# A change to a kernel

A Trainium2 kernel in raw Bass. Each change is traced through the code before it is run; then its result is given, and at the end why.

## The inputs

From the reference program:

~~~python
D_MODEL = 1024
BATCH = 1
SEQ = 1024
DEPTH = 1
DEC_BATCH = 8
DEC_SEQ = 4
PAST_LEN = 512
PAGE_SIZE = 128
NSA_HEADS = 8
NSA_KV_HEADS = 2
NSA_GROUP = NSA_HEADS // NSA_KV_HEADS
NSA_HEAD_DIM = 64
NSA_WIDTH = NSA_HEADS * NSA_HEAD_DIM
NSA_KV_WIDTH = NSA_KV_HEADS * NSA_HEAD_DIM
CMP_BLOCK = 32
CMP_STRIDE = 16
CMP_HIDDEN = 2 * NSA_HEAD_DIM
SEL_BLOCK = 64
SEL_TOPN = 16
WINDOW = 512
GLA_HEADS = 4
GLA_KEY_WIDTH = D_MODEL // 2
GLA_VAL_WIDTH = D_MODEL
GLA_DK = GLA_KEY_WIDTH // GLA_HEADS
GLA_DV = GLA_VAL_WIDTH // GLA_HEADS
GLA_GATE_RANK = 16
GLA_GATE_TAU = 16.0
GLA_CHUNK = 32
Q_BLOCK = 128
NORM_EPS = 1e-6
NEG_INF = -1e30
TINY = 1e-30
FORCE_BONUS = 1e4
IN_SIZES = (NSA_WIDTH, 6 * NSA_KV_WIDTH, 3 * NSA_HEADS, NSA_WIDTH, GLA_KEY_WIDTH, GLA_KEY_WIDTH, GLA_VAL_WIDTH, GLA_GATE_RANK, GLA_VAL_WIDTH, 2 * D_MODEL)
D_IN = NSA_WIDTH * 2 + 6 * NSA_KV_WIDTH + 3 * NSA_HEADS + 2 * GLA_KEY_WIDTH + 2 * GLA_VAL_WIDTH + GLA_GATE_RANK + 2 * D_MODEL
~~~

The reference program's inputs, by name, type and shape:

~~~text
x_prompt: float32 [1, 1024, 1024]
x_sample: float32 [8, 4, 1024]
cache_k_cmp: float32 [1, 40, 128, 2, 64]
cache_v_cmp: float32 [1, 40, 128, 2, 64]
cache_k_slc: float32 [1, 40, 128, 2, 64]
cache_v_slc: float32 [1, 40, 128, 2, 64]
cache_k_win: float32 [1, 8, 512, 2, 64]
cache_v_win: float32 [1, 8, 512, 2, 64]
state_gla: float32 [1, 8, 4, 128, 256]
page_table: int32 [8, 4]
norm_g: float32 [1, 1024]
w_in: float32 [1, 1024, 6952]
phi_k_pe: float32 [1, 32, 64]
phi_k_w1: float32 [1, 2048, 128]
phi_k_w2: float32 [1, 128, 64]
phi_v_pe: float32 [1, 32, 64]
phi_v_w1: float32 [1, 2048, 128]
phi_v_w2: float32 [1, 128, 64]
gla_alpha_up: float32 [1, 16, 512]
gla_alpha_b: float32 [1, 512]
gla_norm_g: float32 [1, 256]
w_branch_a: float32 [1, 512, 1024]
w_branch_b: float32 [1, 1024, 1024]
w_out: float32 [1, 1024, 1024]
final_norm_g: float32 [1024]
~~~

## The kernel

This version passes the check below. Parts that the changes do not touch are left out, as marked.

~~~python
from contextlib import ExitStack
import concourse.bass as bass
from concourse import mybir
F32 = mybir.dt.float32
FR = mybir.dt.float32r
I32 = mybir.dt.int32
ALU = mybir.AluOpType
ACT = mybir.ActivationFunctionType
AX = mybir.AxisListType.X
P = 128
D = 1024
KT = D // P
SEQ = 1024
PT = SEQ // P
DB, DS = 8, 4
ST = DB * DS
TILES = PT + 1
TOK = SEQ + ST
NF = TOK // 3
PAST, PAGE, NPAGES, NPOOL = 512, 128, 4, 40
H, G, R, HD = 8, 2, 4, 64
CB, CS = 32, 16
NCP = (SEQ - CB) // CS + 1
NCS = (PAST + DS - CB) // CS + 1
WIN = 512
GH, DK, DV = 4, 128, 256
RANK, TAU = 16, 16.0
CH = 32
EPS, BIG, TINY = 1e-6, 1e30, 1e-30
C_Q, C_KV, C_GATE, C_ZA = 0, 512, 1280, 1304
# ... lines 31 to 36 left out
def hybrid_step(nc, a, outs):
# ... lines 38 to 47 left out
    def sem(name):
        if name not in sem_names:
            sem_names[name] = spare.pop() if spare else ctx.enter_context(
                nc.semaphore(name if stage == 0 else f"{name}_{stage}"))
        return sem_names[name]
# ... lines 53 to 59 left out
    def at(name, shape, offset, dt=F32):
        return nc.alloc_sbuf_tensor_at(name, shape, dt, offset=SB0 + offset)
    def linker(eng, name):
        s = sem(name)
        def link(ins):
            link_count[name] = link_count.get(name, 0) + 1
            ins.then_inc(s, 1)
            eng.wait_ge(s, link_count[name])
        return link
    with ctx:
        ps = ctx.enter_context(nc.psum_tensor("ps", [P, 8, 512], F32))
        ident = at("ident", [P, P], 0)
        tri = at("tri", [P, P], 512)
        small = at("small", [P, 256], 1024)
# ... lines 74 to 80 left out
        hH, hL = (tuple(x[:, n, :, :] for n in range(3)) for x in (hH_all, hL_all))
        RING = HH + 67584
        raw = at("w_raw", [P, 2, KT * P], RING)
        wH = at("wH", [P, 2, KT * P], RING + 12288, FR)
        wL = at("wL", [P, 2, KT * P], RING + 20480, FR)
        REST = RING + 28672
        o_spill = nc.dram_tensor("o_spill", [P, R, SEQ], F32, kind="Internal").ap()
        gate_spill = nc.dram_tensor("gate_spill", [DB, H, DS, 3], F32, kind="Internal").ap()
        orow_spill = nc.dram_tensor("orow_spill", [DB, H, DS, HD], F32, kind="Internal").ap()
        NP = 44
        p_spill = nc.dram_tensor("p_spill", [NP, P, TOK], F32, kind="Internal").ap()
        slope = small[:, 0:8]
        ab_col = small[:, 8:12]
        gn_col = small[:, 12:14]
        ssq = small[:, 16:25]
        rstd = small[:, 32:41]
        qs_col = small[:, 41:45]
        grow = small[:, 48:54].rearrange("p (q c) -> p q c", q=2)
# ... lines 99 to 104 stand in the diff
        t_row, b_row, sl_row, m0, m1, hf = (zcol[:, c:c + 1] for c in range(3, 9))
        bcols = zcol[:, 16:48]
        NB = 4
        NK = PAST + ST
        out_count = {}
        def store(eng, dst, src, name="stored"):
            out_count[name] = out_count.get(name, 0) + 1
            return eng.dma_start(dst, src).then_inc(sem(name), 16)
        def banks(set_, m=P):
            return ps[0:m, 3 * set_:3 * set_ + 3, 0:NF]
        def thirds(x):
            return tuple(x[:, :, NF * n:NF * n + NF] for n in range(3))
        def pieces(t):
            c, end, found = P * t, P * t + rows_of(t), []
            while c < end:
                w = min(end, NF * (c // NF) + NF) - c
# ... lines 121 to 133 left out
        tiles = [Tile("key", j, w_cols(w_in, C_KV + P * c)) for j, c in enumerate((0, 1, 2, 4, 3, 5))]
# ... lines 135 to 138 left out
        FIRST = len(tiles)
# ... lines 140 to 150 left out
        for kind, i in late:
# ... lines 152 to 159 left out
        class Ring:
            def __init__(self, tiles, raw, wH, wL, nraw, whole, of=""):
                self.tiles, self.raw, self.wH, self.wL, self.nraw, self.whole, self.of = tiles, raw, wH, wL, nraw, whole, of
            def load(self, eng, c):
                if c >= self.nraw:
                    eng.wait_ge(sem(f"{self.of}w_low"), c - self.nraw + 1)
                self.start(eng, c)
            def start(self, eng, c):
                t = self.tiles[c]
                view = self.raw[:, c % self.nraw, 0:t.kt * t.m].rearrange("p (k c) -> p k c", c=t.m)
                for rows, col, n, src in t.parts:
                    eng.dma_start(view[rows, :, col:col + n], src).then_inc(sem(f"{self.of}w_loaded{c % self.nraw}"), 16)
            def loaded(self, eng, c):
                eng.wait_ge(sem(f"{self.of}w_loaded{c % self.nraw}"),
                            16 * sum(len(t.parts) for t in self.tiles[c % self.nraw:c + 1:self.nraw]))
            def high(self, act, c):
                self.loaded(act, c)
                if c >= 2:
                    self.tile_done(act, c - 2)
                    act.wait_ge(sem(f"{self.of}w_low"), c - 1)
                n = self.tiles[c].kt * self.tiles[c].m
                nc.scalar.activation(self.wH[:, c % 2, 0:n], self.raw[:, c % self.nraw, 0:n], ACT.Copy)\
                    .then_inc(sem(f"{self.of}w_high"), 1)
            def low(self, dve, c):
                dve.wait_ge(sem(f"{self.of}w_high"), c + 1)
                if c >= 2:
                    self.tile_done(dve, c - 2)
                n = self.tiles[c].kt * self.tiles[c].m
                nc.vector.tensor_tensor(self.wL[:, c % 2, 0:n], self.raw[:, c % self.nraw, 0:n],
                                        self.wH[:, c % 2, 0:n].bitcast(F32), ALU.subtract).then_inc(sem(f"{self.of}w_low"), 1)
            def tile_done(self, eng, c):
                if c < self.whole:
# ... lines 192 to 197 stand in the diff
                    for i, (w, x) in enumerate(((self.wH, xH), (self.wH, xL), (self.wL, xH))):
                        mm = nc.tensor.matmul(ps[0:t.m, bank, 0:NF], w[:, c % 2, t.m * k:t.m * k + t.m],
                                              x[n][:, k, :], start=(k == 0 and i == 0),
                                              stop=(k == t.kt - 1 and i == 2))
                return mm
        ring = Ring(tiles, raw, wH, wL, 2, FIRST)
        qT = at("qT", [P, R, TOK], REST)
        kT = at("kT", [P, 2, TOK], REST + 16896)
        vtok = at("vtok", [P, TILES, 256], REST + 25344)
        kcT = at("kcT", [P, 2, TOK], REST + 34560)
        vT = at("vT", [P, 2, TOK], REST + 43008)
        x_all = at("x_all", [P, TILES, D], REST + 51456)
# ... lines 210 to 217 stand in the diff
        vc = at("vc", [P, P], REST + 83648)
        kcs = at("kcs", [P, DB, NCS], REST + 84160)
        vcs = at("vcs", [NCS, DB, P], REST + 85152)
        def fm_tile(j):
            return (kcT[:, 0, :], kcT[:, 1, :], kT[:, 0, :], kT[:, 1, :], vT[:, 0, :], vT[:, 1, :])[j]
        def gather_cmp(pool, n):
            if n >= NPG:
                pool.wait_ge(sem("pT_done"), n - NPG + 1)
            src = a[("cache_k_cmp", "cache_v_cmp")[n // DB]].rearrange("o n (s j) g d -> (o n s) (j g d)", j=4)
            pool.indirect_dma_start(pages[:, n % NPG, :], None, src,
                                    bass.IndirectOffsetOnAxis(ap=idx[:, n % DB:n % DB + 1], axis=0))\
                .then_inc(sem(f"page_loaded{n % NPG}"), 16)
        w1 = at("w1", [P, 16, P], REST + 43008)
        w1L = at("w1L", [P, 16, P], REST + 43008, FR)
        w1H = [at("w1Ha", [P, 8, P], RING + 8192, FR), at("w1Hb", [P, 8, P], REST + 96288, FR)]
# ... lines 233 to 237 left out
        def w1_high(act, kv):
            act.wait_ge(sem("w1_loaded"), 16 * (kv + 1))
            for j in range(2):
                nc.scalar.activation(w1H[j][:, :, :], w1[:, 8 * j:8 * j + 8, :], ACT.Copy).then_inc(sem("w1_high"), 1)
        def bias_rows(dve, link, kv):
# ... lines 243 to 245 left out
            for s in range(16):
                col = pe2[:, kv, s:s + 1]
                if s == 0:
                    ins = nc.vector.tensor_scalar(bsumw[:, :], w1[:, s, :], col, None, ALU.mult)
                else:
                    ins = nc.vector.scalar_tensor_tensor(out=bsumw[:, :], in0=w1[:, s, :], scalar=col, in1=bsumw[:, :],
                                                         op0=ALU.mult, op1=ALU.add)
                link(ins)
            dve.sem_inc(sem("bias_rows"), 1)
# ... lines 255 to 280 left out
        def tiles_by(u):
            c, n, t, bank = unit_of(u)
# ... lines 283 to 291 left out
        def pe_units(pe, count=1):
            for u in units("pe", count):
                c, n, t, bank = unit_of(u)
                if n == t.thirds[0]:
                    pe.wait_ge(sem("w_low"), c + 1)
# ... lines 297 to 300 left out
                ring.products(c, n, bank, hH, hL).then_inc(sem("u_done"), 1)
        def act_units(act, count=1, weights=True):
            for u in units("act", count):
                c, n, t, bank = unit_of(u)
# ... lines 305 to 307 left out
                nc.scalar.activation(stg[:, u % NSTG, :], ps[:, bank, 0:NF], func,
                                     scale=DK ** -0.5 if t.kind == "gq" else 1.0).then_inc(sem("f_act"), 1)
                if weights:
                    rounded_weights(act, u)
        def dve_units(dve, count=1, weights=True):
            for u in units("dve", count):
                c, n, t, bank = unit_of(u)
                if t.kind in ("za", "zb"):
                    dve.wait_ge(sem("f_act"), u + 1)
                    z, x = stg[:, u % NSTG, :], ps[:, bank, 0:NF]
                    if t.kind == "za":
                        ins = nc.vector.tensor_tensor(z, x, z, ALU.mult)
                    else:
                        ins = nc.vector.scalar_tensor_tensor(out=z, in0=x, scalar=gn_col[:, t.i % 2:t.i % 2 + 1], in1=z,
                                                             op0=ALU.mult, op1=ALU.mult)
                    ins.then_inc(sem("f_dve"), 1)
                if weights:
                    weight_rests(dve, u)
        def sp_units(sp, count=1):
            for u in units("sp", count):
                c, n, t, bank = unit_of(u)
                if n == t.thirds[0] and c + 3 < NT:
                    ring.load(sp, c + 3)
# ... lines 331 to 339 stand in the diff
        block = joined.enter_context(nc.Block())
        @block.tensor
        def _(pe):
# ... lines 343 to 355 stand in the diff
                if c >= 2:
                    pe.wait_ge(sem("t_act"), c - 1)
                for n in range(3):
                    mm = ring.products(c, n, 3 * (c % 2) + n, hH, hL)
                    if n < 2:
# ... lines 361 to 388 stand in the diff
                n = rows_of(t)
                if t == 0:
                    pe.wait_ge(sem("t_act"), NKEY)
                if t >= 1:
                    pe.wait_ge(sem("ktok_copied"), t)
                    pe.wait_ge(sem("v_copied"), t)
                for j in range(6):
                    mm = nc.tensor.transpose(ps[0:n, 6 + j // 4, P * (j % 4):P * (j % 4) + P],
                                             fm_tile(j)[:, P * t:P * t + n], ident[:, :])
                mm.then_inc(sem("tok_done"), 1)
            def turn_gates():
                for t in range(TILES):
                    n = rows_of(t)
                    mm = nc.tensor.transpose(ps[0:n, 7, 24 * t:24 * t + 24], gaT[0:24, P * t:P * t + n],
                                             ident[0:24, 0:24])
# ... lines 404 to 406 left out
            for c in range(2, FIRST):
                tile(c)
            pe.wait_ge(sem("t_act"), FIRST - 1)
            pe_units(pe)
            pe.wait_ge(sem("t_act"), FIRST)
            turn_gates()
            pe.wait_ge(sem("ga_low"), 1)
            pe_units(pe, 8)
# ... lines 415 to 420 stand in the diff
            pool.affine_select(out=ident[:, :], in_=ident[:, :], compare_op=ALU.not_equal, fill=1.0,
# ... lines 422 to 438 stand in the diff
            pool.wait_ge(sem("slopes"), H)
            for g in range(G):
                for r in range(R):
                    pool.memset(qs_col[HD * g:HD * g + HD, r:r + 1], -HD ** -0.5 / slope_of(r, g))\
                        .then_inc(sem("qscales"), 1)
                pool.wait_ge(sem("qscales"), R * (g + 1))
            for q in range(4):
                pool.iota(pbase[32 * q:32 * q + 32, :], pattern=[[0, 1]], base=0,
# ... lines 447 to 452 stand in the diff
                gather_cmp(pool, n)
# ... lines 454 to 506 stand in the diff
                rr = slice(32 * q, 32 * q + 32)
                link(nc.vector.tensor_scalar(
                    idx[rr, :], pt_all[rr, :].rearrange("p (b g) -> p b g", g=NPAGES)[:, :, q],
                    32, None, ALU.mult))
                link(nc.vector.tensor_tensor(idx[rr, :], idx[rr, :], pbase[rr, :].to_broadcast([32, DB]), ALU.add))
            dve.sem_inc(sem("idx_ready"), 1)
            for c in range(FIRST):
                for t in keys_turned(c):
# ... lines 515 to 517 left out
                ring.low(dve, c + 2)
# ... lines 519 to 523 left out
            dve.wait_ge(sem("vectors"), 16 * 6)
# ... lines 525 to 529 left out
        @block.scalar
        def _(act):
            def squares(i):
                for t in range(*norm_groups[i]):
                    n = rows_of(t)
                    act.wait_ge(sem(f"x_loaded{t}"), 16)
                    if t >= 1:
                        act.wait_ge(sem("squares"), t)
                    nc.scalar.activation(junk1[0:n, 0:D], x_all[0:n, t, :], ACT.Square,
# ... lines 539 to 581 stand in the diff
                for t in keys_turned(c):
                    n = rows_of(t)
                    act.wait_ge(sem("tok_done"), t + 1)
                    nc.scalar.activation(vtok[0:n, t, :], ps[0:n, 7, 0:256], ACT.Copy).then_inc(sem("v_copied"), 1)
                ring.high(act, c + 2)
                t = tiles[c]
                act.wait_ge(sem("f_done"), c + 1)
                if t.kind == "ga":
                    nc.scalar.activation(split3(gS[64:80, :]), ps[64:80, 3 * (c % 2):3 * (c % 2) + 3, 0:NF], ACT.Copy)\
                        .then_inc(sem("ga_high"), 1)
                    nc.scalar.activation(split3(gaT[:, :]), banks(c % 2, 32), ACT.Copy).then_inc(sem("t_act"), 1)
                    continue
                if t.kind == "q":
                    dst, scale = qT[:, t.i, :], qs_col[:, t.i:t.i + 1]
                else:
                    dst, scale = fm_tile(t.i), 1.0
                nc.scalar.activation(split3(dst), banks(c % 2, t.m), ACT.Copy, scale=scale).then_inc(sem("t_act"), 1)
# ... lines 599 to 602 left out
            nc.scalar.activation(gate[0:ST, PT, :], ps[0:ST, 7, 24 * PT:24 * PT + 24], ACT.Sigmoid)\
                .then_inc(sem("gate_ready"), 1)
            act_units(act, 4)
            w1_high(act, 0)
            act_units(act, 4)
        @block.sync
        def _(sp):
            def load_x(t):
                src = a["x_prompt"][0, P * t:P * t + P, :] if t < PT else \
# ... lines 612 to 618 stand in the diff
            load_x(3)
            load_x(4)
            ring.load(sp, 1)
            for t in range(5, TILES):
                load_x(t)
            ring.load(sp, 2)
            def store_tokens():
                for j, (pd, sd) in enumerate(((p_kc, s_kc), (p_vc, s_vc), (p_ks, s_ks), (p_kw, s_kw),
                                              (p_vs, s_vs), (p_vw, s_vw))):
                    src, col = (ktok, P * j) if j < 4 else (vtok, P * (j - 4))
                    win = j in (3, 5)
                    t0 = PT - WIN // P if win else 0
                    name = "ktok_stored" if j < 4 else "stored"
                    store(sp, pd[0, 0].rearrange("(t p) g d -> p t (g d)", p=P), src[:, t0:PT, col:col + P], name)
# ... lines 633 to 644 left out
            sp.wait_ge(sem("ktok_copied"), TILES)
            sp.wait_ge(sem("v_copied"), TILES)
# ... lines 647 to 650 left out
        NX, ROW = 4 + G * NB, 33
        xH = at("xH", [P, NX, 8 * ROW], REST + 51200, FR)
        xr = at("xr0", [P, NX, 8 * ROW], REST + 63872)
        xL = at("xL", [P, NX, 8 * ROW], REST + 63872, FR)
# ... lines 655 to 662 left out
        def _(pe):
# ... lines 664 to 675 left out
            def hidden(st):
                kv, half = divmod(st, 2)
# ... lines 678 to 684 left out
                for s in range(16):
                    wH, wL = w1H[s // 8][:, s % 8, :], w1L[:, s, :]
# ... lines 687 to 739 left out
        def _(pool):
# ... lines 741 to 747 left out
            pool.sem_inc(sem("z_iota"), 1)
            pool.wait_ge(sem("gate_done"), 1)
            link(nc.gpsimd.memset(gS[0:64, :].bitcast(F32), 0.0))
            pool.sem_inc(sem("gS_zero2"), 1)
# ... lines 752 to 761 left out
        def page_of(copy, eng, par, n, name):
            eng.wait_ge(sem("pT_done"), n + 1)
            for g in range(G):
                ins = copy(xr[HD * par:HD * par + HD, 4 + NB * g + n % NB, :].rearrange(
# ... lines 766 to 768 left out
            ins.then_inc(sem("cX_" + name), 1)
# ... lines 770 to 774 left out
        def _(dve):
# ... lines 776 to 786 left out
            def kX_low(kv):
                dve.wait_ge(sem("kX_high"), kv + 1)
                for i in range(2):
                    ins = nc.vector.tensor_tensor(key_part(xL, i), key_part(xr, i), key_part(xH, i).bitcast(F32), ALU.subtract)
                ins.then_inc(sem("kX_low"), 1)
            def silu(st):
                kv, half = divmod(st, 2)
# ... lines 794 to 838 left out
            for g in range(G):
                rows = slice(HD * g, HD * g + HD)
                for r in range(R):
                    ins = nc.vector.tensor_scalar(kc[rows, r, g, 0:NCP], ps[rows, 1, 0:NCP], slope_of(r, g), None,
                                                  ALU.mult)
                ins.then_inc(sem("c2_copied"), 1)
# ... lines 845 to 863 left out
        def _(act):
            copy = lambda dst, src: nc.scalar.activation(dst, src, ACT.Copy)
            def batches(st):
                if st >= 1:
                    act.wait_ge(sem("hid_done"), st)
                for n in range(NB * st, NB * st + NB):
                    page_of(copy, act, 1, n, "act")
                    if n % 2 == 1:
                        act.wait_ge(sem("cX_dve"), n + 1)
                        act.wait_ge(sem("cX_act"), n + 1)
                        copy(pair(xH, n // 2), pair(xr, n // 2)).then_inc(sem("cX_high"), 1)
                        act_units(act, weights=(st > 0))
            def kX_high(kv):
                act.wait_ge(sem("kX_raw"), 8 * (kv + 1))
                for i in range(2):
                    ins = copy(key_part(xH, i), key_part(xr, i))
                ins.then_inc(sem("kX_high"), 1)
            def activations(st):
                kv, half = divmod(st, 2)
# ... lines 883 to 889 left out
                for src, c0, n in spans:
                    for i, func in enumerate((ACT.Identity, ACT.Sigmoid)):
                        dst = hid[:, i, c0:c0 + NCP] if n == 1 else \
                            hid[:, i, c0:c0 + NSH].rearrange("p (b c) -> p b c", b=NB)
                        nc.scalar.activation(dst, src, func, bias=cbias[:, kv:kv + 1]).then_inc(sem("hid_read"), 1)
# ... lines 895 to 914 left out
            nc.scalar.activation(gS[0:16, :], gS[64:80, :].bitcast(F32), ACT.Copy).then_inc(sem("gS_ready"), 1)
# ... lines 916 to 1027 left out
        kt = [at("kt0", [P, TOK], 107712), at("kt1", [P, TOK], 48320)]
# ... lines 1029 to 1036 left out
        S = at("S", [P, 3, DV], 146112)
# ... lines 1038 to 1107 left out
        def wo_high(act, j):
            act.wait_ge(wo_sem(j), 16 if j in (5, 6) else 16 * min(j + 1, 6))
            nc.scalar.activation(woH[j // 4][:, :, P * (j % 4):P * (j % 4) + P],
                                 wo_raw(j).rearrange("p (k c) -> p k c", c=P), ACT.Copy).then_inc(sem("wo_high"), 1)
# ... lines 1112 to 1153 left out
        def diagonal_products(h, t):
            i, bank, c0 = h % 2, t // 4, P * (t % 4)
# ... lines 1156 to 1178 left out
        def decay_gate(pe, h, n):
            nc.tensor.matmul(ps[:, gate_bank(h, n), 0:NF], aupS[0:112, DK * h:DK * h + DK],
                             gS[0:112, NF * n:NF * n + NF], start=True, stop=True).then_inc(sem("g_done"), 1)
        def turn_v(pe, h, p):
            bank, j = value_bank(h, p), turned_tile(h, p)
# ... lines 1184 to 1238 left out
        def later_queries(link, h):
# ... lines 1240 to 1242 left out
            scaled(Q2[i][:, :, :].unsqueeze(2), qd[i], h, 3, d[:, :, 9:10]).then_inc(sem("elem_done"), 1)
        def tail_sums(link, h):
# ... lines 1245 to 1247 left out
            tt(seqs_of(kt[i]), seqs_of(ki[i]), ends.to_broadcast([P, DB, DS]), ALU.mult).then_inc(sem("tails_ready"), 1)
# ... lines 1249 to 1251 left out
        def gate_out(act, h, n):
# ... lines 1253 to 1257 left out
            nc.scalar.activation(zl[:, NF * n:NF * n + NF], ps[:, gate_bank(h, n), 0:NF], ACT.Identity,
                                 bias=ab_col[:, h:h + 1]).then_inc(sem("zl_part" if n < 2 else "zl_copied"), 1)
# ... lines 1260 to 1267 left out
        def log_above(act, h):
            act.wait_ge(sem("act_link"), h + 1)
            nc.scalar.activation(ls_of(h), ls_of(h), ACT.Ln, bias=1.0).then_inc(sem("log1p_ready"), 1)
# ... lines 1271 to 1273 left out
        def exps(act, h):
# ... lines 1275 to 1281 left out
            nc.scalar.activation(eb_of(h)[:, :], bsum_of(h), ACT.Exp, scale=1.0 / TAU).then_inc(sem("from_act"), 1)
            nc.scalar.activation(e1_of(h), bsum_of(h), ACT.Exp, scale=-1.0 / TAU).then_inc(sem("from_act"), 1)
        def turned(act, h, p):
            bank, j = value_bank(h, p), turned_tile(h, p)
# ... lines 1286 to 1288 left out
            if j < 4:
                ins = nc.scalar.activation(vh[h % 2][:, 2 * j:2 * j + 2, :],
                                           ps[:, bank, :].rearrange("p (t c) -> p t c", t=2), ACT.Copy)
            else:
                ins = nc.scalar.activation(vh[h % 2][:, PT, :], ps[:, bank, 0:DV], ACT.Copy)
            ins.then_inc(sem("gv_copied"), 1)
# ... lines 1295 to 1374 left out
        def _(pe):
# ... lines 1376 to 1410 left out
            def scores(m):
# ... lines 1412 to 1418 left out
                bank = 4 if upper(m) else 0
# ... lines 1420 to 1480 left out
            def turn_probs(u):
                pe.wait_ge(sem("z_probs"), u + 1)
                if ZU[u][1] == 2:
                    nc.tensor.transpose(ps[0:NCS, 3, 0:P], zPc[:, ZU[u][0], :], ident[:, :]).then_inc(sem("zPT_done"), 1)
# ... lines 1485 to 1487 left out
                nc.tensor.transpose(ps[0:ST, 3, 3 * P:4 * P], zS[:, PAST:NK], ident[:, :]).then_inc(sem("zPa_done"), 1)
            def turn_rest():
                nc.tensor.transpose(ps[:, 3, 0:P], zS[:, 3 * P:4 * P], ident[:, :]).then_inc(sem("zPT_done"), 1)
# ... lines 1491 to 1582 left out
        def _(pool):
# ... lines 1584 to 1599 left out
            pool.sem_inc(sem("Qb_zero"), 1)
# ... lines 1601 to 1609 left out
            def first_biases():
# ... lines 1611 to 1625 left out
                pool.sem_inc(sem("z_bias"), 1)
            def reset_of(x):
# ... lines 1628 to 1630 left out
                pool.sem_inc(sem("g_reset"), 1)
# ... lines 1632 to 1652 left out
            pool.sem_inc(sem("g_masks"), 1)
# ... lines 1654 to 1658 left out
            pool.sem_inc(sem("g_masks"), 1)
            pool.wait_ge(sem("av_done"), ncut)
            link(nc.gpsimd.memset(decs[1][:, :, :], 1.0))
            pool.sem_inc(sem("g_masks"), 1)
            reset_of(resets[2])
        @block.vector
        def _(dve):
# ... lines 1666 to 1669 left out
            def cmp_score(i):
# ... lines 1671 to 1675 left out
                nc.vector.tensor_tensor(t, ps[:, i % 2, :], cdist[:, i % 2, :], ALU.add).then_inc(sem("cmp_scored"), 1)
# ... lines 1677 to 1740 left out
            def scale(n):
# ... lines 1742 to 1751 left out
            def drain(j):
# ... lines 1753 to 1757 left out
                nc.vector.tensor_tensor(o, o, ps[:, 6 + j % 2, :], ALU.add).then_inc(sem("o_added"), 1)
# ... lines 1759 to 1785 left out
            def copy_probs(u):
# ... lines 1787 to 1794 left out
                nc.vector.tensor_copy(zPT[0:ST, 4, :], ps[0:ST, 3, 3 * P:4 * P]).then_inc(sem("zPa_copied"), 1)
# ... lines 1796 to 1913 left out
        def _(act):
            copy = lambda dst, src: nc.scalar.activation(dst, src, ACT.Copy)
            def cmp_exp(i):
# ... lines 1917 to 1919 left out
                nc.scalar.activation(cE[:, i % 2, :], cD[:, i % 2, :], ACT.Exp, scale=-1.0).then_inc(sem("cmp_exp"), 1)
# ... lines 1921 to 2023 left out
        def _(sp):
# ... lines 2025 to 2028 left out
            for b in range(DB):
                sp.dma_start(gate_spill[b].rearrange("x t c -> t c x"),
                             gate[DS * b:DS * b + DS, PT, :].rearrange("t (c x) -> t c x", c=3),
                             allow_slow_non_contiguous=True).then_inc(sem("gate_spilled"), 16)
            for r in range(R - 1):
                if r == 1:
                    sp.wait_ge(sem("gate_spilled"), 16 * DB)
# ... lines 2036 to 2073 left out
            sp.dma_start(orow_spill[NB:DB].rearrange("b x t d -> (b x t) d"), orow[:, 1, :]).then_inc(sem("orow_spilled"), 16)
# ... lines 2075 to 2079 left out
        def _(pe):
            def core(h):
                i = h % 2
                last = h + 1 == GH
                if h >= 1:
# ... lines 2085 to 2089 left out
                    pe.wait_ge(sem("sS_ready"), DB * h)
# ... lines 2091 to 2117 left out
                if last:
                    pe.wait_ge(sem("oN_loaded"), 32 * DB)
# ... lines 2120 to 2190 left out
            def tile(c):
# ... lines 2192 to 2195 left out
                xH, xL = (thirds(x) for x in ((oH, oL) if t.kind == "wa" else (ogH, ogL)))
# ... lines 2197 to 2213 left out
            pe.wait_ge(sem("sS_ready"), DB * GH)
# ... lines 2215 to 2258 left out
        def _(pool):
# ... lines 2260 to 2267 left out
            def normed(h):
                pool.wait_ge(sem("g_rstd"), 1 if h + 1 < GH else 2)
                for t in range(PT):
                    nc.gpsimd.tensor_scalar(ogv[:, t, h, :], ogv[:, t, h, :], grv[:, t, h:h + 1], None, ALU.mult)\
                        .then_inc(sem("og_normed"), 1)
# ... lines 2273 to 2281 left out
            nc.gpsimd.memset(mixS[:, :, 2 * ST:3 * ST].bitcast(F32), 0.0).then_inc(sem("mixS_ready"), 1)
            for f in range(KT):
                pool.wait_ge(sem("mix_low"), f + 1)
                nc.gpsimd.tensor_copy(mixS[:, f, 0:ST], mixL[f][:, SEQ:TOK].bitcast(F32)).then_inc(sem("mixS_ready"), 1)
        @block.vector
        def _(dve):
            link = linker(dve, "dve_link")
            def masked(h, j):
# ... lines 2290 to 2292 left out
                tt(AT[:, 512 * j:512 * j + 512].rearrange("p (t i) -> p t i", t=4),
                   ps[:, j, :].rearrange("p (t i) -> p t i", t=4),
                   tri[:, :].unsqueeze(1).to_broadcast([P, 4, P]), ALU.mult).then_inc(sem("at_copied"), 1)
            def state(h, t):
# ... lines 2297 to 2301 left out
                if t >= 1:
# ... lines 2303 to 2306 left out
                    ins = nc.vector.scalar_tensor_tensor(out=dst, in0=S[:, t % 3, :], scalar=decs[h % 2][:, t, 10:11],
                                                         in1=u, op0=ALU.mult, op1=ALU.add)
                else:
                    ins = nc.vector.tensor_copy(dst, u)
                ins.then_inc(sem("S_ready"), 1)
            def sample(h):
# ... lines 2313 to 2315 left out
                tt(ATs[:, :], ps[0:ST, 3, 2 * P:2 * P + ST], tris[:, :], ALU.mult).then_inc(sem("sA_ready"), 1)
            def sample_states(h):
                dve.wait_ge(sem("su_done"), h + 1)
                for b in range(DB):
                    s = state_of(h)[:, b, :]
                    nc.vector.scalar_tensor_tensor(out=s, in0=s,
                                                   scalar=ebs_of(h)[:, DS * b + DS - 1:DS * b + DS],
                                                   in1=ps[:, (3, 4, 5, 7)[b % 4], DV * (b // 4):DV * (b // 4) + DV],
                                                   op0=ALU.mult, op1=ALU.add).then_inc(sem("sS_ready"), 1)
            def variance(i):
                part = norm_parts[i]
                link(nc.vector.tensor_scalar(part(grv), part(gsv), 1.0 / DV, EPS, ALU.mult, ALU.add))
                dve.sem_inc(sem("g_var"), 1)
            def inverse_sd(i):
                part = norm_parts[i]
# ... lines 2331 to 2501 left out
        def _(act):
            squares = 0
# ... lines 2504 to 2518 left out
            def sd(i):
                part = norm_parts[i]
# ... lines 2521 to 2576 left out
            for h in range(GH):
                nc.scalar.activation(ogv[0:ST, PT, h, :], ogv[0:ST, PT, h, :], ACT.Copy,
                                     scale=grv[0:ST, PT, h:h + 1]).then_inc(sem("sample_normed"), 1)
# ... lines 2580 to 2752 left out
~~~

## The check

Each version is built for the chip and then run in the instruction-level simulator with its race detector on. The run must end, and the outputs must be finite and agree with the reference within bounds. A version can fail by a data race, a semaphore race, a deadlock, NaN or inf, wrong values, a read of memory that it has not written, or a refusal by the build. The simulator fills memory that was never written with NaN and refuses most reads of bytes that still belong to an earlier tile. The race detector takes semaphore waits and drains, with what follows from them, as order. Queue order serves between TensorE's matmuls and transposes, except in the row-tile case below; on another engine it does not order a compute instruction's write after an earlier compute instruction's read, whatever the distance. It also counts as data races, when nothing orders them, two engines on one PSUM bank and 32-partition quadrant, reads included; two matmuls from different row tiles of one tiling mode into one bank and quadrant; and two Pool instructions in which different Q7 cores both read or both write the same 16 partitions, the cores being counted from each operand's start partition. A wait on an engine's compute instruction covers its earlier compute instructions. Most reads of SBUF or PSUM bytes last written under another tensor's name are refused, padding included.

## Change 1, to the kernel above

~~~diff
--- before.py
+++ after.py
@@ -99,6 +99,7 @@
         pe2 = small[:, 64:96].rearrange("p (v s) -> p v s", v=2)
         pt_all = small[:, 128:160].bitcast(I32)
         pbase = small[:, 160:161].bitcast(I32)
+        eps_col = small[:, 57:58]
         zcb = small[:, 161:192]
         zcol = small[:, 192:256]
         pi, hi, si = (zcol[:, c:c + 1].bitcast(I32) for c in (0, 1, 2))
@@ -192,6 +193,14 @@
                     eng.wait_ge(sem(f"{self.of}f_done"), c + 1)
                 else:
                     eng.wait_ge(sem("u_done"), sum(len(t.thirds) for t in self.tiles[self.whole:c + 1]))
+            def products_of(self, kind, c, n, bank, xH, xL, start, stop):
+                t = self.tiles[c]
+                w = self.wL if kind == "rest of w" else self.wH
+                x = xL if kind == "rest of x" else xH
+                for k in range(t.kt):
+                    mm = nc.tensor.matmul(ps[0:t.m, bank, 0:NF], w[:, c % 2, t.m * k:t.m * k + t.m], x[n][:, k, :],
+                                          start=start and k == 0, stop=stop and k == t.kt - 1)
+                return mm
             def products(self, c, n, bank, xH, xL, k0=0, k1=KT):
                 t = self.tiles[c]
                 for k in range(k0, min(k1, t.kt)):
@@ -210,8 +219,8 @@
         ktok = at("ktok", [P, TILES, 512], REST + 51456)
         NSTG = 5
         stg = at("stg", [P, NSTG, NF], REST + 89248)
-        ngb = at("ngb", [P, D], REST + 88320)
         junk1 = at("junk1", [P, D], REST + 92416)
+        grow1 = at("grow1", [1, D], REST + 101152)
         NPG = 4
         pages = at("pages", [P, NPG, 512], REST + 101152)
         kc = at("kc", [P, R, G, 64], REST + 81600)
@@ -331,9 +340,13 @@
                 unit_out(sp, u)
                 sp.dma_start(spill_of(t.kind, t.i)[:, NF * n:NF * n + NF], stg[:, u % NSTG, :])\
                     .then_inc(sem(f"p_stored{u % NSTG}"), 16)
-        norm_groups = ((0, 1), (1, 2), (2, 3), (3, 5), (5, 7), (7, TILES))
-        def x_bank(t):
-            return 6 - 2 * (t % 2)
+        norm_groups = tuple((t, t + 1) for t in range(PT - 1)) + ((PT - 1, TILES),)
+        x_bank = (6, 1, 6, 6, 1, 6, 6, 6, 2)
+        nth_turned = {t: n for n, t in enumerate((0, 1, 2, 3, 4, 5, 6, 8, 7), 1)}
+        def xT_of(t):
+            if t == PT:
+                return ps[:, x_bank[t], 0:KT * ST].rearrange("p (k c) -> p k c", c=ST)
+            return ps[:, x_bank[t]:x_bank[t] + 2, :].rearrange("p b (k c) -> p (b k) c", c=P)
         def keys_turned(c):
             return range(TILES)[2 * (c - NKEY):2 * (c - NKEY) + 2] if c >= NKEY else range(0)
         joined = ExitStack()
@@ -343,13 +356,12 @@
             def turn_x(t):
                 n = rows_of(t)
                 pe.wait_ge(sem("xn_ready"), t + 1)
-                if t >= 2:
-                    pe.wait_ge(sem("h_low"), t - 1)
-                b = x_bank(t)
+                if x_needs[t]:
+                    pe.wait_ge(sem("h_low"), x_needs[t])
                 for k in range(KT):
-                    mm = nc.tensor.transpose(ps[:, b + k // 4, P * (k % 4):P * (k % 4) + n],
-                                             x_all[0:n, t, P * k:P * k + P], ident[0:n, 0:n])
+                    mm = nc.tensor.transpose(xT_of(t)[:, k, 0:n], x_all[0:n, t, P * k:P * k + P], ident[0:n, 0:n])
                 mm.then_inc(sem("xT_done"), 1)
+            x_needs = (0, 0, 1, 3, 2, 4, 6, 7, 5)
             def tile(c):
                 if c >= 1:
                     pe.wait_ge(sem("w_low"), c + 1)
@@ -361,28 +373,47 @@
                         for t in keys_turned(c)[n:n + 1]:
                             turn_keys(t)
                 mm.then_inc(sem("f_done"), 1)
+            def spread_g():
+                pe.wait_ge(sem("ng_loaded"), 16)
+                for j in range(2):
+                    mm = nc.tensor.matmul(ps[:, 4 + j, :], tri[0:1, :], grow1[:, 512 * j:512 * j + 512],
+                                          start=True, stop=True)
+                mm.then_inc(sem("ng_spread"), 1)
             def first_tiles():
-                half = KT // 2
+                def part(kind, c, n, start=False, stop=False):
+                    return ring.products_of(kind, c, n, 3 * c + n, hH, hL, start, stop)
+                spread_g()
                 for t in range(3):
                     turn_x(t)
+                pe.wait_ge(sem("w_high"), 1)
+                pe.wait_ge(sem("h_high"), 3)
+                part("high", 0, 0, start=True)
                 pe.wait_ge(sem("w_low"), 1)
+                part("rest of w", 0, 0)
                 pe.wait_ge(sem("h_low"), 3)
-                ring.products(0, 0, 0, hH, hL, 0, half)
+                part("rest of x", 0, 0, stop=True)
                 turn_x(3)
+                pe.wait_ge(sem("w_high"), 2)
+                part("high", 1, 0, start=True)
                 turn_x(4)
-                ring.products(0, 0, 0, hH, hL, half, KT)
+                pe.wait_ge(sem("w_low"), 2)
+                part("rest of w", 1, 0)
                 turn_x(5)
-                pe.wait_ge(sem("w_low"), 2)
-                ring.products(1, 0, 3, hH, hL, 0, half)
+                part("rest of x", 1, 0, stop=True)
+                pe.wait_ge(sem("h_high"), 6)
+                pe.wait_ge(sem("h_low"), 5)
+                part("high", 0, 1, start=True)
+                part("rest of w", 0, 1)
+                pe.wait_ge(sem("h_low"), 6)
                 turn_x(6)
-                ring.products(1, 0, 3, hH, hL, half, KT)
+                part("rest of x", 0, 1, stop=True)
+                pe.wait_ge(sem("xn_ready"), TILES)
+                part("high", 1, 1, start=True)
+                turn_x(8)
+                part("rest of w", 1, 1)
                 turn_x(7)
-                pe.wait_ge(sem("h_low"), 6)
-                ring.products(0, 1, 1, hH, hL, 0, half)
-                turn_x(8)
-                ring.products(0, 1, 1, hH, hL, half, KT)
+                part("rest of x", 1, 1, stop=True)
                 pe.wait_ge(sem("h_low"), TILES)
-                ring.products(1, 1, 4, hH, hL)
                 ring.products(0, 2, 2, hH, hL).then_inc(sem("f_done"), 1)
                 ring.products(1, 2, 5, hH, hL).then_inc(sem("f_done"), 1)
             def turn_keys(t):
@@ -415,6 +446,7 @@
         @block.gpsimd
         def _(pool):
             pool.memset(ssq, 1.0).then_inc(sem("consts"), 1)
+            pool.memset(eps_col, EPS).then_inc(sem("eps_set"), 1)
             for m in (ident, tri):
                 pool.memset(m[:, :], 0.0 if m is ident else 1.0).then_inc(sem("consts0"), 1)
             pool.wait_ge(sem("consts0"), 2)
@@ -422,17 +454,6 @@
                                base=0, pattern=[[-1, P]], channel_multiplier=1).then_inc(sem("consts"), 1)
             pool.affine_select(out=tri[:, :], in_=tri[:, :], compare_op=ALU.is_ge, fill=0.0,
                                base=0, pattern=[[1, P]], channel_multiplier=-1).then_inc(sem("consts"), 1)
-            pool.dma_start(ab_col, a["gla_alpha_b"].rearrange("o (k p) -> p (o k)", p=P),
-                           allow_slow_non_contiguous=True).then_inc(sem("vectors"), 16)
-            pool.dma_start(gn_col, a["gla_norm_g"].rearrange("o (k p) -> p (o k)", p=P),
-                           allow_slow_non_contiguous=True).then_inc(sem("vectors"), 16)
-            for v, name in enumerate(("phi_k_pe", "phi_v_pe")):
-                for par in range(2):
-                    pool.dma_start(pe2[HD * par:HD * par + HD, v, :],
-                                   a[name][0].rearrange("(s q) d -> q d s", q=2)[par],
-                                   allow_slow_non_contiguous=True).then_inc(sem("vectors"), 16)
-            pool.dma_start(pt_all, a["page_table"].rearrange("b g -> (b g)").unsqueeze(0)
-                           .to_broadcast([P, DB * NPAGES])).then_inc(sem("table"), 16)
             for r in range(R):
                 for g in range(G):
                     pool.memset(slope[:, G * r + g:G * r + g + 1], slope_of(r, g)).then_inc(sem("slopes"), 1)
@@ -447,6 +468,18 @@
                           channel_multiplier=1).then_inc(sem("pbase"), 1)
                 pool.wait_ge(sem("pbase"), q + 1)
             pool.memset(gS[64:128, :].bitcast(F32), 0.0).then_inc(sem("gS_zero"), 1)
+            pool.wait_ge(sem(f"x_loaded{TILES - 1}"), 16)
+            pool.dma_start(ab_col, a["gla_alpha_b"].rearrange("o (k p) -> p (o k)", p=P),
+                           allow_slow_non_contiguous=True).then_inc(sem("vectors"), 16)
+            pool.dma_start(gn_col, a["gla_norm_g"].rearrange("o (k p) -> p (o k)", p=P),
+                           allow_slow_non_contiguous=True).then_inc(sem("vectors"), 16)
+            for v, name in enumerate(("phi_k_pe", "phi_v_pe")):
+                for par in range(2):
+                    pool.dma_start(pe2[HD * par:HD * par + HD, v, :],
+                                   a[name][0].rearrange("(s q) d -> q d s", q=2)[par],
+                                   allow_slow_non_contiguous=True).then_inc(sem("vectors"), 16)
+            pool.dma_start(pt_all, a["page_table"].rearrange("b g -> (b g)").unsqueeze(0)
+                           .to_broadcast([P, DB * NPAGES])).then_inc(sem("table"), 16)
             pool.wait_ge(sem("gS_zero"), 1)
             pool.wait_ge(sem("idx_ready"), 1)
             for n in range(NPG):
@@ -454,53 +487,43 @@
         @block.vector
         def _(dve):
             link = linker(dve, "dve_link")
-            def variance(i):
-                t0, t1 = norm_groups[i]
-                dve.wait_ge(sem("squares"), t1)
-                link(nc.vector.tensor_scalar(rstd[:, t0:t1], ssq[:, t0:t1], 1.0 / D, EPS, ALU.mult, ALU.add))
-                dve.sem_inc(sem("var_ready"), 1)
+            g_rows = ps[:, 4:6, :].rearrange("p b c -> p (b c)")
             def normed(i):
                 t0, t1 = norm_groups[i]
                 dve.wait_ge(sem("sd_ready"), i + 1)
-                link(nc.vector.reciprocal(rstd[:, t0:t1], ssq[:, t0:t1]))
+                link(nc.vector.reciprocal(rstd[:, t0:t1], rstd[:, t0:t1]))
                 if i == 0:
-                    dve.wait_ge(sem("ng_loaded"), 16)
+                    dve.wait_ge(sem("ng_spread"), 1)
                 for t in range(t0, t1):
                     n = rows_of(t)
-                    nc.vector.scalar_tensor_tensor(out=x_all[0:n, t, :], in0=x_all[0:n, t, :],
-                                                   scalar=rstd[0:n, t:t + 1], in1=ngb[0:n, :],
+                    x = x_all[0:n, t, :]
+                    nc.vector.scalar_tensor_tensor(out=x, in0=x, scalar=rstd[0:n, t:t + 1], in1=g_rows[0:n, :],
                                                    op0=ALU.mult, op1=ALU.mult).then_inc(sem("xn_ready"), 1)
             def low_of_h(t):
-                b = x_bank(t)
-                dve.wait_ge(sem("h_high"), t + 1)
+                dve.wait_ge(sem("h_high"), nth_turned[t])
                 for x, c, w, off in pieces(t):
-                    ins = nc.vector.tensor_tensor(hL[x][:, :, c:c + w],
-                                                  ps[:, b:b + 2, :].rearrange("p b (k c) -> p (b k) c", c=P)[:, :, off:off + w],
+                    ins = nc.vector.tensor_tensor(hL[x][:, :, c:c + w], xT_of(t)[:, :, off:off + w],
                                                   hH[x][:, :, c:c + w].bitcast(F32), ALU.subtract)
                 ins.then_inc(sem("h_low"), 1)
-            variance(0)
             normed(0)
-            variance(1)
             normed(1)
+            normed(2)
             low_of_h(0)
-            variance(2)
-            normed(2)
             low_of_h(1)
             ring.low(dve, 0)
             low_of_h(2)
-            variance(3)
             normed(3)
             ring.low(dve, 1)
+            normed(4)
+            normed(5)
             low_of_h(3)
-            variance(4)
-            normed(4)
             low_of_h(4)
-            variance(5)
-            normed(5)
             low_of_h(5)
+            normed(6)
+            normed(7)
             low_of_h(6)
+            low_of_h(8)
             low_of_h(7)
-            low_of_h(8)
             dve.wait_ge(sem("table"), 16)
             dve.wait_ge(sem("pbase"), 4)
             for q in range(NPAGES):
@@ -539,43 +562,43 @@
                                          accum_out=ssq[0:n, t:t + 1]).then_inc(sem("squares"), 1)
             def root(i):
                 t0, t1 = norm_groups[i]
-                act.wait_ge(sem("var_ready"), i + 1)
                 act.wait_ge(sem("squares"), t1)
-                nc.scalar.activation(ssq[:, t0:t1], rstd[:, t0:t1], ACT.Sqrt).then_inc(sem("sd_ready"), 1)
+                nc.scalar.activation(rstd[:, t0:t1], ssq[:, t0:t1], ACT.Sqrt, bias=eps_col, scale=1.0 / D)\
+                    .then_inc(sem("sd_ready"), 1)
             def high_of_h(t):
-                b = x_bank(t)
-                act.wait_ge(sem("xT_done"), t + 1)
+                act.wait_ge(sem("xT_done"), nth_turned[t])
                 for x, c, w, off in pieces(t):
-                    ins = nc.scalar.activation(hH[x][:, :, c:c + w],
-                                               ps[:, b:b + 2, :].rearrange("p b (k c) -> p (b k) c", c=P)[:, :, off:off + w],
-                                               ACT.Copy)
+                    ins = nc.scalar.activation(hH[x][:, :, c:c + w], xT_of(t)[:, :, off:off + w], ACT.Copy)
                 ins.then_inc(sem("h_high"), 1)
+            act.dma_start(grow1[:, :], a["norm_g"]).then_inc(sem("ng_loaded"), 16)
             act.wait_ge(sem("consts"), 1)
+            act.wait_ge(sem("eps_set"), 1)
             nc.scalar.activation(rstd[:, TILES - 1:TILES], ssq[:, 0:1], ACT.Sqrt).then_inc(sem("table_ready"), 1)
             act.wait_ge(sem("table_ready"), 1)
-            squares(0)
-            root(0)
-            squares(1)
-            root(1)
+            for i in range(3):
+                squares(i)
+                root(i)
             high_of_h(0)
-            squares(2)
-            root(2)
             high_of_h(1)
             ring.high(act, 0)
             high_of_h(2)
             squares(3)
             root(3)
             ring.high(act, 1)
-            high_of_h(3)
             squares(4)
             root(4)
-            high_of_h(4)
             squares(5)
             root(5)
+            high_of_h(3)
+            high_of_h(4)
+            squares(6)
+            root(6)
             high_of_h(5)
+            squares(7)
+            root(7)
             high_of_h(6)
+            high_of_h(8)
             high_of_h(7)
-            high_of_h(8)
             act.wait_ge(sem("qscales"), H)
             act.wait_ge(sem("gS_zero"), 1)
             for c in range(FIRST):
@@ -612,7 +635,6 @@
                     a["x_sample"].rearrange("b s d -> (b s) d")
                 sp.dma_start(x_all[0:rows_of(t), t, :], src).then_inc(sem(f"x_loaded{t}"), 16)
             load_x(0)
-            sp.dma_start(ngb[:, :], a["norm_g"][0].unsqueeze(0).to_broadcast([P, D])).then_inc(sem("ng_loaded"), 16)
             load_x(1)
             load_x(2)
             ring.load(sp, 0)
~~~

### Trace

1. Hunks in order.
- `eps_col = small[:, 57:58]`: a new fp32 column.
- `products_of`: one of three product kinds per call, over all `k`.
- `ngb` removed; `grow1` added, `[1, D]` at REST+101152.
- `x_bank` becomes a tuple, with `nth_turned` and `xT_of`; norm groups become eight.
- `turn_x` takes its waits from `x_needs`.
- `spread_g` fills PSUM banks 4 and 5; `first_tiles` is reordered.
- Pool: `eps_set` memset added; seven DMAs moved behind `x_loaded8`.
- DVE: `variance` removed; `normed` reads `g_rows` in PSUM; order changed.
- ACT: `root` folds mean and epsilon; DMA of `norm_g`; order changed.
- SP: the `ngb` load is gone.

2. Epsilon and root. The nearest printed columns of `small` are 48:54 (`grow`) and 64:96 (`pe2`), so 57 clashes with no printed name. Pool writes it with `eps_set`; ACT executes `act.wait_ge(sem("eps_set"), 1)` before any root. `root(i)` waits `squares` >= t1, the tick of the last accumulator write. Group 7 covers columns 7 and 8; tile 8 fills only 32 rows of column 8, but `memset(ssq, 1.0)` filled the rest and `consts` was waited. The warm-up Sqrt writes `rstd` column 8 and `table_ready` orders it before `root(7)`. The result, sqrt(ssq/D + eps), equals the old one. DVE then waits `sd_ready` i+1 and inverts in place, with `link` ordering the scalar read. `var_ready` has lost both its waits and its increments.

3. Gamma through the PE. `tri` keeps 1 where column minus row >= 0, so `tri[0:1, :]` is all ones. The matmul has K=1, M=128, N=512 fp32: one bank each for 4 and 5, every row equal to `norm_g`. `act.dma_start(grow1...)` writes the row and `pe.wait_ge(sem("ng_loaded"), 16)` orders the read. Is `tri` finished? `first_tiles` itself has no `consts` wait; the call and the lines before it (404 to 406) are left out. The old transposes also needed `ident` from Pool, and no printed PE line orders that, so a wait must sit there. Whether its value also covers `tri` (third `consts` tick) cannot be seen.

4. `grow1` occupies REST+101152 to 105248, the first half of `pages` (8192 bytes), so the footprint does not grow. `w1Hb` ends at 100384 and `junk1` at 96512. The page gather waits `idx_ready`, which DVE signals after `normed(0)` waited `ng_spread`; the PE read is over by then.

5. `normed` operands: `x` in SBUF, `g_rows[0:n, :]` in PSUM, scalar in SBUF. The Trainium skill's PSUM page allows one PSUM tensor input for VectorE, and that is the count here. The 1024 contiguous fp32 span two banks; the advanced-details page says one instruction may read several banks.

6. When may bank 4 be overwritten? `part("high", 1, 1, start=True)` targets 3*1+1 = 4, after `pe.wait_ge(sem("xn_ready"), TILES)`. Nine ticks means all nine gamma reads are complete. Bank 5 is written later still, by `products(1, 2, 5...)`.

7. Transpose banks. Tiles 0, 2, 3, 5, 6, 7 use 6 and 7; tiles 1 and 4 use 1 and 2; tile 8 uses bank 2, 8*32 = 256 columns. `h_low` ticks in order 0,1,2,3,4,5,6,8,7.
- Tile 2 needs 1 (tile 0 read). Tile 3 needs 3 (tile 2). Tile 4 needs 2 (tile 1).
- Tile 5 needs 4 (tile 3). Tile 6 needs 6 (tile 5). Tile 7 needs 7 (tile 6). Tile 8 needs 5 (tile 4).
Each names the previous occupant. DVE's rest waits `h_high`, so an `h_low` tick also covers ACT's read. `part("high", 0, 1)` into bank 1 waits `h_low` 5, after tile 4. `products(0, 2, 2...)` into bank 2 waits `h_low` 9, after tile 8.

8. ACT against DVE on one bank: `high_of_h(1)` is on 1 and 2 while `low_of_h(0)` is on 6 and 7. `high_of_h(2)` needs turn 3, which itself needed `h_low` 1. `high_of_h(8)` is on 2 beside `low_of_h(6)` on 6 and 7; `high_of_h(7)` needs turn 9, behind `h_low` 7. No shared bank.

9. `nth_turned`: PE turns 0..6, 8, 7, so tile 8 is eighth and tile 7 ninth. ACT and DVE call their halves in the same order, so each tick names the right tile.

10. Operand readiness. Third 0 is columns 0 to 351, tiles 0 to 2: `h_high` 3, `w_high` 1, then `w_low` 1, then `h_low` 3 before `xL`. Third 1 is 352 to 703, tiles 2 to 5: `h_high` 6, and `h_low` 6 before its `rest of x`. Tile 1 of weights has `w_high` 2 and `w_low` 2 before use. Third 2 waits for all nine.

11. Accumulation. `start` is true only on the high part's k=0, `stop` only on the last part. Groups stay open across transposes: bank 3 across tiles 4 (1, 2) and 5 (6, 7); bank 1 across tile 6; bank 4 across tiles 8 (2) and 7 (6, 7). No start flag falls into an open bank, and the three kinds sum to what `products` summed. The tile 8 transposes and the K=1 matmul start at partition 0, so no second row tile enters.

12. Deadlock by hand. DVE `normed(0..2)` needs three roots and the spread: no cycle. Turns 0 and 1, high 0, low 0, turn 2, high 1, low 1, `ring.high(0)`, `ring.low(0)`, high 2, low 2 bring `h_low` to 3. Root 3, `ring.high(1)`, roots 4 and 5 let DVE reach xn 6 before low 3. PE: turn 3, turn 4 (xn 5, `h_low` 2), turn 5 (`h_low` 4, from turn 3). ACT high 3, high 4, root 6, high 5; DVE low 5 gives 6, then normed 6 and 7 with root 7 after high 5. Turn 6, then xn 9, turn 8, low 6 gives 7, turn 7. Low 8 and low 7 end at 9. No cycle.

13. Moved Pool DMAs wait `x_loaded8`, which SP issues before `ring.load(sp, 2)`, behind only plain loads. DVE waits `table` before the index and `vectors` before its own readers; Pool's `idx_ready` wait comes after issuing them. Nothing circular.

14. `f_done` 1 comes from the last matmul for weight tile 0 and 2 for weight tile 1; earlier parts precede them on PE, so ACT's bank reads and weight-slot reuse stay ordered.

15. Weighing: no printed fault. The riskiest new access is gamma held in bank 4 while products later claim it, closed by `pe.wait_ge(sem("xn_ready"), TILES)`. The residual doubt is the unprinted `consts` count before `spread_g` and unseen users of column 57. The forecast is a pass.

Verdict before the run: it passes the check (chance of passing: 83 in 100).

### Result

The version passed the check. It also gave the right result on a Trainium2 chip.

## Why change 1 passed

A near version failed with a data race:

~~~text
PsumBankConflict: PSUM bank conflict (core 0): Activation READ(ps) and the earlier PE WRITE(ps) both use PSUM bank 6, partitions 0-31, and nothing orders them: the earlier instruction is PE instruction #158 and engine Activation is only synchronized with PE instructions through #146.
Prior Instruction I-269 :  PE Matmult out=[dt.float32@ps_set+3456:[[4096, 128], [1, 128]]] in=[dt.float32@ident_49_set:[[128, 128], [1, 128]], dt.float32@x_all_66_set+7552:[[9216, 128], [1, 128]]] start_tensor_calc=True stop_tensor_calc=True is_transpose=True tile_size=(128, 128) tile_position=(0, 0) 
[cut]
~~~

From that version to this one:

~~~diff
--- before.py
+++ after.py
@@ -343,4 +343,5 @@
         norm_groups = tuple((t, t + 1) for t in range(PT - 1)) + ((PT - 1, TILES),)
         x_bank = (6, 1, 6, 6, 1, 6, 6, 6, 2)
+        nth_turned = {t: n for n, t in enumerate((0, 1, 2, 3, 4, 5, 6, 8, 7), 1)}
         def xT_of(t):
             if t == PT:
@@ -500,5 +501,5 @@
                                                    op0=ALU.mult, op1=ALU.mult).then_inc(sem("xn_ready"), 1)
             def low_of_h(t):
-                dve.wait_ge(sem("h_high"), t + 1)
+                dve.wait_ge(sem("h_high"), nth_turned[t])
                 for x, c, w, off in pieces(t):
                     ins = nc.vector.tensor_tensor(hL[x][:, :, c:c + w], xT_of(t)[:, :, off:off + w],
@@ -522,6 +523,6 @@
             normed(7)
             low_of_h(6)
+            low_of_h(8)
             low_of_h(7)
-            low_of_h(8)
             dve.wait_ge(sem("table"), 16)
             dve.wait_ge(sem("pbase"), 4)
@@ -566,5 +567,5 @@
                     .then_inc(sem("sd_ready"), 1)
             def high_of_h(t):
-                act.wait_ge(sem("xT_done"), t + 1)
+                act.wait_ge(sem("xT_done"), nth_turned[t])
                 for x, c, w, off in pieces(t):
                     ins = nc.scalar.activation(hH[x][:, :, c:c + w], xT_of(t)[:, :, off:off + w], ACT.Copy)
@@ -597,6 +598,6 @@
             root(7)
             high_of_h(6)
+            high_of_h(8)
             high_of_h(7)
-            high_of_h(8)
             act.wait_ge(sem("qscales"), H)
             act.wait_ge(sem("gS_zero"), 1)
~~~

The order of turns is the easiest thing to break: PE runs `turn_x(8)` before `turn_x(7)`, and `xT_done` only counts turns. `nth_turned` therefore gives tile 8 the value 8 and tile 7 the value 9, and `act.wait_ge(sem("xT_done"), nth_turned[t])` uses it, with `high_of_h(8)` called before `high_of_h(7)`.

The near version waited `t + 1`, so `high_of_h(7)` passed at 8, which `turn_x(8)` supplies.

The message shows the consequence. In `ps+3456`, 3456 = 6*512 + 384, which is bank 6, k=3. In `x_all_66_set+7552`, 7552 = 7*1024 + 384, which is tile 7, k=3. ACT was ordered only through PE #146. Counting on, the eight matmuls of `part("rest of w", 1, 1)` and four transposes of tile 7 give #158. So #146 is likely the last transpose of tile 8.

The rule is in the message and on the Trainium skill's PSUM page: two engines on one bank and quadrant need an order, reads included. The PSUM page says such a collision raises an error on the chip; the near version on a chip is not run.

The trace in hindsight. Step 9 decided it: tile 8 is the eighth turn and tile 7 the ninth, and each wait names its own tile. Step 7's bank needs recount correctly, as do step 12's order and step 4's byte ranges.



Step 3 rested on left-out lines: that a wait covering `tri` precedes `spread_g`. The pass settles that doubt for the simulator, and the chip run gave right values; it also settles the doubt about column 57 of `small`. Step 15 named bank 4 as the riskiest access, closed by `pe.wait_ge(sem("xn_ready"), TILES)`; the near version broke instead at the place that step 9 closes.

To carry over. When a producer's order of tiles is changed while its semaphore only counts completions, recompute each consumer's wait value from the new order, not the tile index, and check that the tick names the tile whose PSUM bank is read.
